# A change to a kernel

A Trainium2 kernel in Tile. Each change is traced through the code before it is run; then its result is given, and at the end why.

## The inputs

From the reference program:

~~~python
D_MODEL = 1024
BATCH = 1
SEQ = 512
DEPTH = 1
CHUNK = 64
ATT_HEADS = 8
HEAD_DIM = 64
ATT_WIDTH = ATT_HEADS * HEAD_DIM
LRU_WIDTH = D_MODEL - ATT_WIDTH
LRU_BLOCKS = 8
LRU_BLOCK_DIM = LRU_WIDTH // LRU_BLOCKS
CONV_WIDTH = 4
LRU_C = 8.0
Q_BLOCK = 128
N_GROUPS = 4
EXPERTS_PER_GROUP = 8
TOP_K_INNER = 2
D_EXPERT = 256
RMS_EPS = 1e-6
IN_SIZES = (ATT_WIDTH, ATT_WIDTH, ATT_WIDTH, ATT_HEADS, LRU_WIDTH, LRU_WIDTH)
IN_COLS = sum(IN_SIZES)
kernel_name = 'hymba_fox_rglru_hmoe_block'
_drawn_inputs = setup_inputs
def setup_inputs(seed: int = 0) -> dict:
    key = jax.random.key(seed)
    ks = jax.random.split(key, 24)
    nrm = jax.random.normal
    L, D, G, E, F = DEPTH, D_MODEL, N_GROUPS, EXPERTS_PER_GROUP, D_EXPERT
    a0 = jax.random.uniform(ks[10], (L, LRU_WIDTH), minval=0.9, maxval=0.999)
    sig = a0 ** (1.0 / LRU_C)
    lam = jnp.log(sig) - jnp.log1p(-sig)
    return {
        'x': nrm(ks[0], (BATCH, SEQ, D), jnp.float32),
        'mix_norm': 1.0 + 0.05 * nrm(ks[1], (L, D), jnp.float32),
        'w_in': nrm(ks[2], (L, D, IN_COLS), jnp.float32) * D ** -0.5,
        'b_forget': jnp.linspace(1.0, 6.0, ATT_HEADS, dtype=jnp.float32) + 0.1 * nrm(ks[3], (L, ATT_HEADS), jnp.float32),
        'conv_w': nrm(ks[4], (L, CONV_WIDTH, LRU_WIDTH), jnp.float32) * CONV_WIDTH ** -0.5,
        'conv_b': 0.02 * nrm(ks[5], (L, LRU_WIDTH), jnp.float32),
        'w_a': nrm(ks[6], (L, LRU_BLOCKS, LRU_BLOCK_DIM, LRU_BLOCK_DIM), jnp.float32) * LRU_BLOCK_DIM ** -0.5,
        'b_a': 0.02 * nrm(ks[7], (L, LRU_BLOCKS, LRU_BLOCK_DIM), jnp.float32),
        'w_x': nrm(ks[8], (L, LRU_BLOCKS, LRU_BLOCK_DIM, LRU_BLOCK_DIM), jnp.float32) * LRU_BLOCK_DIM ** -0.5,
        'b_x': 0.02 * nrm(ks[9], (L, LRU_BLOCKS, LRU_BLOCK_DIM), jnp.float32),
        'lru_lambda': lam,
        'w_out': nrm(ks[11], (L, D, D), jnp.float32) * D ** -0.5,
        'ffn_norm': 1.0 + 0.05 * nrm(ks[12], (L, D), jnp.float32),
        'w_group': nrm(ks[13], (L, D, G), jnp.float32) * D ** -0.5,
        'b_group': 0.01 * nrm(ks[14], (L, G), jnp.float32),
        'w_inner': nrm(ks[15], (L, G, D, E), jnp.float32) * D ** -0.5,
        'b_inner': 0.01 * nrm(ks[16], (L, G, E), jnp.float32),
        'w_gate': nrm(ks[17], (L, G, E, D, F), jnp.float32) * D ** -0.5,
        'w_up': nrm(ks[18], (L, G, E, D, F), jnp.float32) * D ** -0.5,
        'w_down': nrm(ks[19], (L, G, E, F, D), jnp.float32) * F ** -0.5,
        'final_norm': 1.0 + 0.05 * nrm(ks[20], (D,), jnp.float32),
    }
def setup_inputs(seed=0):
    import zlib
    import numpy as np
    out = dict(_drawn_inputs(seed))
    spreads = {}
    factors = {'b_a': 29.923, 'b_x': 6.488, 'b_group': 3.851, 'b_inner': 3.699}
    for name, (base, spread) in spreads.items():
        noise = np.random.default_rng([zlib.crc32(name.encode()), seed]).standard_normal(out[name].shape)
        drawn = base * np.exp(spread * noise) if base else spread * noise
        out[name] = __import__('jax').numpy.asarray(drawn.astype(out[name].dtype))
    for name, factor in factors.items():
        out[name] = (out[name] * factor).astype(out[name].dtype)
    return out
~~~

## The kernel

This version passes the check below. Parts that the changes do not touch are left out, as marked.

~~~python
from contextlib import ExitStack
import concourse.bass as bass
import concourse.tile as tile
from concourse import mybir
from concourse._compat import with_exitstack
from concourse.masks import make_identity
F32 = mybir.dt.float32
F32R = mybir.dt.float32r
BF16 = mybir.dt.bfloat16
F16 = mybir.dt.float16
I32 = mybir.dt.int32
AF = mybir.ActivationFunctionType
ALU = mybir.AluOpType
AX = mybir.AxisListType
PSUM = bass.MemoryType.PSUM
P = 128
D = 1024
T = 512
NT = T // P
KT = D // P
NH = 8
DH = 64
NG = 4
EG = 8
NE = NG * EG
NS = NE - EG
F = 256
CAP = 32
EPS = 1e-6
H2S = 2.0 ** 16
CS = 2.0 ** 15
C1 = 2.0 ** 11
NRING = 12
SLOT = 2080
NRING_M = 4
NRING_B = 2
# ... lines 37 to 43 stand in the diff
                 w_out, ffn_norm, w_group, b_group, w_inner, b_inner, w_gate, w_up, w_down, final_norm, out):
    nc = tc.nc
    def pool(name, bufs=1, **kw):
        return tc.alloc_tile_pool(name=name, bufs=bufs, reuse_waits="tile", **kw)
    pinned = [0]
    def pin(ins, level=1):
        if pinned[0] >= level:
            tc.keep_in_program_order(ins)
        return ins
    def mm(out_, lhsT, rhs, start, stop):
        pin(nc.tensor.matmul(out=out_, lhsT=lhsT, rhs=rhs, start=start, stop=stop))
    def mm3(out_, lhs, rhs, start, stop):
        (ah, al), (bh, bl) = lhs, rhs
        mm(out_, ah, bh, start, False)
        mm(out_, ah, bl, False, False)
        mm(out_, al, bh, False, stop)
    def tr(out_, in_, n=P):
        pin(nc.tensor.transpose(out=out_, in_=in_, identity=ident[0:n, 0:n]))
    def tt(out_, a, b, op):
        return pin(nc.vector.tensor_tensor(out=out_, in0=a, in1=b, op=op), 2)
    def ts(out_, a, s1, op0, s2=None, op1=ALU.bypass):
        pin(nc.vector.tensor_scalar(out=out_, in0=a, scalar1=s1, scalar2=s2, op0=op0, op1=op1), 2)
    def stt(out_, a, s, b, op0, op1):
        pin(nc.vector.scalar_tensor_tensor(out=out_, in0=a, scalar=s, in1=b, op0=op0, op1=op1), 2)
    def tt_copy(out_, a):
        pin(nc.vector.tensor_copy(out=out_, in_=a), 2)
    def act(out_, in_, func, **kw):
        pin(nc.scalar.activation(out=out_, in_=in_, func=func, **kw), 2)
    def split(hi, lo, src, eng=None):
        act(hi, src, AF.Copy)
        if eng is None:
            return tt(lo, src, hi.bitcast(F32), ALU.subtract)
        return eng.tensor_tensor(out=lo, in0=src, in1=hi.bitcast(F32), op=ALU.subtract)
    def load(out_, in_):
        return tc.keep_in_program_order(nc.sync.dma_start(out=out_, in_=in_))
    def newton(y, t, v):
        tt(t, y, y, ALU.mult)
        stt(t, t, -0.5, v, ALU.mult, ALU.mult)
        stt(y, t, 1.5, y, ALU.add, ALU.mult)
    def rsqrt(ssq, seed_act):
        shape = list(ssq.shape)
        v, y, t = (work.tile(shape, F32, name=f"rs_{i}", tag=f"rs_{i}{shape[1]}", bufs=2) for i in range(3))
        ts(v, ssq, 1.0 / D, ALU.mult, EPS, ALU.add)
        if seed_act:
            act(y, ssq, AF.Sqrt, scale=1.0 / D, bias=eps[:, 0:1])
            nc.vector.reciprocal(out=y, in_=y)
            newton(y, t, v)
        else:
            ts(y.bitcast(I32), v.bitcast(I32), -0.5, ALU.mult, float(0x5F3759DF), ALU.add)
            for _ in range(3):
                newton(y, t, v)
        return y
    def log1p_half(e, tag):
        shape = list(e.shape)
        s, s2, a = (work.tile(shape, F32, name=f"lp_{i}", tag=f"{tag}{i}") for i in range(3))
        ts(s, e, 2.0, ALU.add)
        nc.vector.reciprocal(out=s, in_=s)
# ... lines 101 to 107 left out
    def bc(ap, shape, axis):
        return ap.unsqueeze(axis).broadcast_to(list(shape))
    keep = pool("keep")
    small = pool("small", bufs=2)
    hold = pool("hold", bufs=3)
    work = pool("work")
    ring = pool("ring", bufs=NRING, side="right")
    attn = pool("attn", side="right")
    ps = pool("ps", space=PSUM)
    def psum(tag):
        return ps.tile([P, 512], F32, name="ps_" + tag, tag=tag, bufs={"mm": 2, "tr": 2, "lg": 3, "pv": 1}[tag])
    def slot(dt=F32):
        return ring.tile([P, SLOT], dt, name="slot", tag="slot")
# ... lines 121 to 124 left out
    def w4(name, shape=None, dt=F32):
        return work.tile(shape or [P, D], dt, name=name, tag="w4", bufs=2)
    def w2(name, shape=None, dt=F32):
        return work.tile(shape or [P, T], dt, name=name, tag="w2", bufs=6)
    def hold8():
        return hold.tile([P, 2048], F32R, name="hold8", tag="hold8")
    xs = keep.tile([P, NT, D], F32, name="xs")
# ... lines 132 to 159 left out
    ident = keep.tile([P, P], F32, name="ident")
# ... lines 161 to 167 left out
    def norm_x(t):
# ... lines 169 to 171 left out
        inv = rsqrt(ssq, True)
# ... lines 173 to 176 left out
    def transpose_h(t, h):
        for kk in range(2):
            pt = psum("tr")
# ... lines 180 to 216 left out
    for r0, n, src in ((0, 16, conv_w[0].rearrange("w (c p) -> (w c) p", p=P)),
                       (16, 4, conv_b[0].rearrange("(c p) -> c p", p=P)),
                       (20, 4, b_a[0].rearrange("(c b) j -> c (b j)", b=2)),
                       (24, 4, b_x[0].rearrange("(c b) j -> c (b j)", b=2)),
                       (28, 4, lru_lambda[0].rearrange("(c p) -> c p", p=P))):
# ... lines 222 to 256 left out
    iota1 = keep.tile([P, CAP], F16, name="iota1")
    nc.gpsimd.tensor_copy(out=iota1, in_=iota_f)
    before = work.tile([P, EG, EG], BF16, name="before")
# ... lines 260 to 289 left out
    def run(gen):
        for _ in gen:
            pass
# ... lines 293 to 318 left out
        act(ti_, ti_, AF.Sqrt, scale=0.25)
# ... lines 320 to 331 left out
        act(g2, g2, AF.Tanh, scale=0.7978845608028654)
# ... lines 333 to 348 left out
    pt = psum("tr")
# ... lines 350 to 355 left out
    act(el, el, AF.Exp, scale=-1.0)
# ... lines 357 to 374 left out
    lf = work.tile([P, NT, NH], F32, name="lf", bufs=1)
# ... lines 376 to 379 left out
        act(ef, ef, AF.Exp, scale=-1.0)
# ... lines 381 to 383 left out
    def cumulate():
        pc = psum("lg")
# ... lines 386 to 391 left out
    def cumulate_q():
        pt = psum("tr")
# ... lines 394 to 418 left out
        for kk in range(2):
# ... lines 420 to 461 left out
    def logits(qb, hd):
# ... lines 463 to 474 left out
        nc.vector.reduce_max(out=nb, in_=pl[:, 0:n], axis=AX.X, negate=True)
        ts(nb, nb, c1, ALU.subtract, c1, ALU.add)
        pe = w2("pe")
        act(pe[:, 0:n], pl[:, 0:n], AF.Exp, bias=nb[:, 0:1], accum_out=sm)
        return pe, sm
    def normalize(qb, pe, sm):
        n = (qb + 1) * P
        nc.vector.reciprocal(out=sm, in_=sm)
        ts(pe[:, 0:n], pe[:, 0:n], sm[:, 0:1], ALU.mult)
    def transpose_p(qb, pe):
        n = (qb + 1) * P
        pt = psum("tr")
        for kt in range(qb + 1):
            tr(pt[:, kt * P:(kt + 1) * P], pe[:, kt * P:(kt + 1) * P])
        pT = w2("pT")
        act(pT[:, 0:n], pt[:, 0:n], AF.Copy)
        return pT
    pvs, oTs = {}, {}
    def weigh(qb, hp, pTs):
        if hp == 0:
            pvs[qb] = psum("pv")
        pv = pvs[qb]
        for kt in range(qb + 1):
            for hh in range(2):
                hd = hp * 2 + hh
                mm(pv[hh * DH:(hh + 1) * DH, hp * P:(hp + 1) * P], vv[:, kt, hd * DH:(hd + 1) * DH],
                   pTs[hh][:, kt * P:(kt + 1) * P], kt == 0, kt == qb)
        if hp == 3:
            oT = work.tile([P, 2, 4, P], F32R, name="oT", bufs=1)
            oTs[qb] = [oT[:, i] for i in range(2)]
            split(oTs[qb][0], oTs[qb][1], pv.rearrange("p (c t) -> p c t", t=P))
    def fill_att(qb):
        for n in range(2):
            yield from out_unit(lambda k: [o[:, k, :] for o in oTs[qb]], wa[n], qb, n)
    lg = work.tile([P, NT, NG + NE], F32, name="lg")
    pos1 = keep.tile([P, NT, NG, EG], F16, name="pos1")
    c16 = keep.tile([P, NT, NG, 3, EG], F16, name="c16")
    over = small.tile([P, 2], F32, name="over", bufs=1)
    cnt = [small.tile([P, NS], F32, name=f"cnt{i}", bufs=1) for i in range(2)]
    h2h, h2l, moe = [], [], []
    def fill_router(t):
        ssq = work.tile([P, 1], F32, name="ssq", bufs=2)
        x_kp = xs[:, t, :].rearrange("t (p k) -> t k p", k=KT)
        h2T = w4("h2T", [P, KT, P])
        act(h2T.rearrange("p k t -> p (k t)"), xs[:, t, :], AF.Square, accum_out=ssq)
        for kk in range(2):
            pt = psum("tr")
            for k in range(4):
                tr(pt[:, k * P:(k + 1) * P], x_kp[:, kk * 4 + k, :])
            if kk:
                act(h2T[:, 4:8, :], pt.rearrange("p (k t) -> p k t", t=P), AF.Copy)
            else:
                nc.vector.tensor_copy(out=h2T[:, 0:4, :], in_=pt.rearrange("p (k t) -> p k t", t=P))
        yield
        inv = rsqrt(ssq, False)
        yield
        pr = psum("tr")
        for k in range(KT):
# ... lines 533 to 539 stand in the diff
            h2h.extend([a[:, 0:D], a[:, D:]])
        if t == 0:
            c = hold.tile([P, 4 * D], F16, name="h2l", tag="hold8")
            h2l.extend([c[:, i * D:(i + 1) * D] for i in range(4)])
# ... lines 544 to 561 stand in the diff
        tt(c[:, :, :, 0], c[:, :, :, 0], bc(before[:, 0:n, 0:n], sh, 1), ALU.mult)
        pin(nc.vector.reduce_sum(out=r, in_=c.rearrange("p t e i f -> p t e (i f)"), axis=AX.X), 2)
    def route(hf):
# ... lines 565 to 586 stand in the diff
        mm(pr[:, 0:NE], stri, mf[:, 0, :], True, True)
        mm(pr[:, NE:2 * NE], onesb, mf[:, 0, :], True, False)
        mm(pr[:, NE:2 * NE], stri, mf[:, 1, :], False, True)
        pn = pr[:, 2 * NE:2 * NE + NS]
        mm(pn, onesb, mf[:, 0, EG:], True, False)
        mm(pn, onesb, mf[:, 1, EG:], False, True)
        if hf:
            tt(cnt[1], pn, cnt[0], ALU.add)
        else:
            tt_copy(cnt[0], pn)
        stt(pos1[:, tl], pr[:, 0:2 * NE].rearrange("p (t g e) -> p t g e", t=2, g=NG), 1.0, msk, ALU.add, ALU.mult)
# ... lines 598 to 621 stand in the diff
        stt(o1, o1, C1, cp[:, :, 1], ALU.mult, ALU.subtract)
        ts(cp[:, :, 2], o1, C1, ALU.mult)
        sh = [P, 2, NG, 3 * EG]
        tt(c16[:, tl].rearrange("p t g i e -> p t g (i e)"), bc(go, sh, 3),
           bc(cp.rearrange("p t i e -> p t (i e)"), sh, 2), ALU.mult)
        yield
    flex, urgent = [fill_gate(), fill_lru()], []
    def fill(units, n):
        while n and units:
            try:
                next(units[0])
                n -= 1
            except StopIteration:
                units.pop(0)
    def after(qb):
        yield from fill_att(qb)
        while lru_parts[0] < 8 + 2 * (qb + 1):
            fill(flex, 1)
        yield from fill_router(qb)
        if qb % 2:
            yield from route(qb // 2)
    items = [(qb, hd) for qb in range(NT) for hd in range(NH)]
    st = {}
    pairs = [(qb, hp) for qb in range(NT) for hp in range(4)]
    stage_q(*pairs[0])
    for i in range(len(items) + 3):
        if i >= PIN_FROM:
            pinned[0] = 1
# ... lines 650 to 655 left out
        if 0 <= i - 2 < len(items):
            st[i - 2].append(transpose_p(items[i - 2][0], st[i - 2][0]))
        if 0 <= i - 3 < len(items):
# ... lines 659 to 661 left out
            if hd == NH - 1 and qb < NT - 1:
                urgent.append(after(qb))
# ... lines 664 to 668 left out
    moe.append(pool("moe", bufs=2, side="right"))
    ident16 = moe[0].tile([P, P], F16, name="ident16", bufs=1)
    nc.gpsimd.tensor_copy(out=ident16, in_=ident)
    slotid = []
    bdm = moe[0].tile([P, 3, 4], F32, name="bdm", bufs=1)
    for i in range(3):
        nc.gpsimd.memset(bdm[:, i], 0.5 / CS / C1 ** i)
    affine(bdm, ALU.is_ge, 0.0, 0, [[0, 3], [-CAP, 4]], 1)
    affine(bdm, ALU.is_ge, 0.0, CAP - 1, [[0, 3], [CAP, 4]], -1)
# ... lines 678 to 680 left out
    slotid.append(moe[0].tile([P, NS // 4], F32, name="slotid", bufs=1))
# ... lines 682 to 685 left out
    ring_b = []
    def pst(tag):
        return psum({"gu": "mm", "gz": "lg", "y": "tr", "tr": "pv"}[tag])
    n_chunk = [0]
    first_load = []
    def chunk():
        i = n_chunk[0] % (NRING + NRING_M + NRING_B)
        n_chunk[0] += 1
        if i >= NRING + NRING_M:
            return ring_b[0].tile([P, 2048], F32, name="slot_b", tag="slot_b", bufs=NRING_B)
        if 8 <= i < 8 + NRING_M:
            return moe[0].tile([P, 2048], F32, name="slot_m", tag="slot_m", bufs=NRING_M)
# ... lines 698 to 700 left out
    def first_rank(g):
        return 0 if g == LIGHT else g * EG
# ... lines 703 to 705 left out
    def experts(g, q):
        if g == 0:
            return [slice(q * 4 + e, q * 4 + e + 1) for e in range(4)]
        r0 = first_rank(g) + q * 4
        lds, vals = nc.values_load_multi_w_load_instructions(
            ids[0][0:1, r0:r0 + 4], engines=[mybir.EngineType.SP], min_val=EG, max_val=NE - 1,
            skip_runtime_bounds_check_because="the ranks of the experts are a permutation, whatever the tokens")
        for ld in lds:
            tc.keep_in_program_order(ld)
        return [bass.ds(v, 1) for v in vals]
    def load_gate_up(ex, kc=2):
        gu = [[None] * 4 for _ in range(KT)]
        ec = 4 // kc
        for k in range(0, KT, kc):
            for e in range(0, 4, ec):
                w = chunk().rearrange("p (e u k f) -> p e u k f", e=ec, u=2, k=kc)
                for e2 in range(ec):
                    for u, src in ((0, wg_v), (1, wu_v)):
                        ld = load(w[:, e2, u], src[ex[e + e2]].rearrange("o p k f -> (o p) k f")[:, k:k + kc])
                        if not first_load:
                            first_load.append(ld)
                            tc.add_manual_dep(ld.ins, last_split[-1].ins.name,
                                              mybir.DependencyInfo(mybir.DependencyClass.NoSync,
                                                                   mybir.DependencyReason.SCHED_ONLY),
                                              reason="the slots go to the output weights first")
                for k2 in range(kc):
                    for e2 in range(ec):
                        gu[k + k2][e + e2] = w[:, e2, :, k2]
        return gu
    def load_down(ex, halves=False):
        dn = [[[], []] for _ in range(2)]
        if halves:
            for n in range(2):
                for j in range(2):
                    w = chunk().rearrange("p (e d) -> p e d", e=4)
                    for e in range(4):
                        load(w[:, e], wd_v[ex[e]].rearrange("o r d -> (o r) d")[j * P:(j + 1) * P, n * 512:(n + 1) * 512])
                        dn[n][j].append(w[:, e])
            return dn
        for j in range(2):
            for e in range(0, 4, 2):
                w = chunk().rearrange("p (e d) -> p e d", e=2)
                for e2 in range(2):
                    load(w[:, e2], wd_v[ex[e + e2]].rearrange("o r d -> (o r) d")[j * P:(j + 1) * P])
                    for n in range(2):
                        dn[n][j].append(w[:, e2, n * 512:(n + 1) * 512])
        return dn
    posp, rank1 = [], []
    def sort_parts():
        def y_tile(i, shape, dt):
            return ring_b[0].tile(shape, dt, name=f"srt{i}", tag=f"y{i}", bufs=2)
        io = iota1[:, 0:NS]
        sq2 = [P, NS, NS]
        key = y_tile(0, [P, NS], F32)
        cmp_ = y_tile(1, sq2, F16)
        stt(key, cnt[1], float(CAP), io, ALU.mult, ALU.add)
        tt(cmp_, bc(key, sq2, 1), bc(key, sq2, 2), ALU.is_le)
        rank1.append(moe[0].tile([P, NS], F32, name="rank1", bufs=1))
        pin(nc.vector.reduce_sum(out=rank1[0], in_=cmp_, axis=AX.X), 2)
        yield
        oh = y_tile(1, sq2, F16)
        tt(oh, bc(rank1[0], sq2, 1), bc(io, sq2, 2), ALU.is_equal)
        ex = y_tile(0, sq2, F16)
        tt(ex[0:1], oh[0:1], bc(io[0:1], [1, NS, NS], 1), ALU.mult)
        ids.append(moe[0].tile([1, NS], I32, name="ids", bufs=1))
        idf = moe[0].tile([1, NS], F32, name="idf", tag="cj", bufs=1)
        pin(nc.vector.reduce_sum(out=idf, in_=ex[0:1], axis=AX.X), 2)
        ts(ids[0], idf, float(EG - 1), ALU.add)
        yield
        light = cnt[0]
        stt(light, rank1[0], float(EG), cnt[0], ALU.is_le, ALU.mult)
        p1 = pos1.rearrange("p t g e -> p t (g e)")[:, :, EG:]
        more = y_tile(0, [P, 2, NS], F16)
        stt(more, p1[:, 2:4], 0.0, bc(light, [P, 2, NS], 1), ALU.is_gt, ALU.mult)
        tt(p1[:, 2:4], p1[:, 2:4], more, ALU.add)
        for hf in range(2):
# ... lines 782 to 794 stand in the diff
        parts = gather_parts(g, hf)
# ... lines 796 to 802 stand in the diff
            s_[h] = moe[0].tile([P, 2, EG, CAP], F32R, name=f"s{h}", bufs=1)
            s16[h] = moe[0].tile([P, 2, EG, CAP], F16, name=f"s16{h}", bufs=1)
            for t in range(2):
                tt(s16[h][:, t], bc(iota1, [P, EG, CAP], 1), bc(place_of(g, 2 * h + t), [P, EG, CAP], 2), ALU.is_equal)
            for t in range(2):
                act(s_[h][:, t], s16[h][:, t], AF.Copy)
        yield s16
        xt = (ring_b if hf else moe)[0].tile([P, KT, EG, CAP], F32, name=f"xg{hf}", bufs=1)
        yield xt
# ... lines 812 to 824 stand in the diff
                tt(dst, src, bc(g8s[:, kk * 2:kk * 2 + 2], [P, 2, 256], 2), ALU.mult)
            yield
    def gate_up(pg, xt, gu, q, ks):
        for k in ks:
            for e in range(4):
                mm(pg[e * CAP:(e + 1) * CAP, :], xt[:, k, q * 4 + e, :],
                   gu[k][e], k == 0, k == KT - 1)
    def places(g, q, hfs, s16):
        n = NS * 3 if g else 12
        pt = pst("gz")
        pc = pst("tr")[:, 0:n] if len(hfs) > 1 else pt[:, 2 * P:2 * P + n]
        sq = [(2 * h + t, s16[h][:, t, q * 4:q * 4 + 4, :].rearrange("p e c -> p (e c)")) for h in hfs for t in range(2)]
        rows = [slice(e * CAP, (e + 1) * CAP) for e in range(4)]
        for i, (t, v) in enumerate(sq):
            for r in rows:
                mm(pt[r, i * P:(i + 1) * P], v[:, r], ident16, True, True)
        for i, (t, v) in enumerate(sq):
            c = c16[:, t, 1:].rearrange("p g i e -> p (g i e)") if g else c16[:, t, 0, :, q * 4:q * 4 + 4]
            for r in rows:
                mm(pc[r], v[:, r], c, i == 0, i == len(sq) - 1)
        sT = {}
        for i, h in enumerate(hfs):
            sT[h] = ring_b[0].tile([P, 2, P], F32R, name=f"sT{h}", bufs=1)
            act(sT[h], pt[:, 2 * i * P:2 * (i + 1) * P].rearrange("p (t s) -> p t s", t=2), AF.Copy)
        cw = moe[0].tile([P, 1], F32, name=f"cw{hfs[0]}")
        if g:
            sh = [P, NG - 1, 3, EG]
            cj = moe[0].tile(sh, F32, name="cj", bufs=1)
            r0 = first_rank(g) + q * 4
            for i in range(3):
                stt(cj[:, :, i], rank1[0].rearrange("p (g e) -> p g e", e=EG), slotid[0][:, r0 // 4:r0 // 4 + 1],
                    pc.rearrange("p (g i e) -> p g i e", i=3, e=EG)[:, :, i], ALU.is_equal, ALU.mult)
            cs = moe[0].tile([P, 3], F32, name="cs", bufs=1)
            nc.vector.reduce_sum(out=cs, in_=cj.rearrange("p g i e -> p i g e"), axis=AX.XY)
            tt(cs, cs, sc3, ALU.mult)
            nc.vector.reduce_sum(out=cw, in_=cs, axis=AX.X)
        else:
            cj = moe[0].tile([P, 3, 4], F32, name="cj", bufs=1)
            tt(cj, pc.rearrange("p (i e) -> p i e", i=3), bdm, ALU.mult)
            nc.vector.reduce_sum(out=cw, in_=cj, axis=AX.XY)
        return sT, cw
    def hidden(pg, cw):
        hg = moe[0].tile([P, F], F32, name="hg", bufs=1)
        act(hg, pg[:, 0:F], AF.Tanh, scale=0.5)
        stt(hg, hg, 1.0, pg[:, 0:F], ALU.add, ALU.mult)
        stt(hg, pg[:, F:2 * F], cw[:, 0:1], hg, ALU.mult, ALU.mult)
        return hg
    def hidden_T(hg, pt=None, c0=0):
        pt = pst("tr") if pt is None else pt
        for j in range(2):
            for e in range(4):
                mm(pt[e * CAP:(e + 1) * CAP, c0 + j * P:c0 + (j + 1) * P],
                   hg[:, j * P + e * CAP:j * P + (e + 1) * CAP], ident, True, True)
        hgT = moe[0].tile([P, 2, P], F32, name="hgT")
        tt_copy(hgT, pt[:, c0:c0 + 2 * P].rearrange("p (j s) -> p j s", j=2))
        return hgT
    def down_mm(py, hgT, dn, n, js=(0, 1)):
        for j in js:
            for e in range(4):
                mm(py[e * CAP:(e + 1) * CAP, :], hgT[:, j, e * CAP:(e + 1) * CAP], dn[n][j][e], j == 0, j == 1)
        return py
    def split_y(py):
        y = [ring_b[0].tile([P, 512], F32R, name=f"y{i}", bufs=2) for i in range(2)]
        split(y[0], y[1], py)
        return y
    def down(hgT, dn, n):
        return split_y(down_mm(pst("y"), hgT, dn, n))
    def scatter_to(pz, y, sT, start=True):
        for t in range(2):
            for i in range(2):
                mm(pz[t], sT[:, t, :], y[i], start and i == 0, i == 1)
    def scatter_mm(y, sT):
        pz = [pst("gz") for _ in range(2)]
        scatter_to(pz, y, sT)
        return pz
    def scatter_add(pz, t, n):
        sl = xs[:, t, n * 512:(n + 1) * 512]
        tt(sl, sl, pz, ALU.add)
    def scatter(y, sT, hf, n):
        pz = scatter_mm(y, sT)
        for t in range(2):
            scatter_add(pz[t], 2 * hf + t, n)
    out_v = out[0].rearrange("(t p) d -> p t d", p=P)
    def square_out(t, n, src):
        sl = slice(n * 512, (n + 1) * 512)
        act(yo[t][:, sl], src, AF.Square, accum_out=sso[t // 2][:, n, t % 2:t % 2 + 1])
        if n == 0:
            nc.gpsimd.tensor_tensor(out=yo[t][:, sl], in0=src, in1=gfin[:, sl], op=ALU.mult)
    def write_out(t, n, i1, src):
        sl = slice(n * 512, (n + 1) * 512)
        if n == 0:
            act(yo[t][:, sl], yo[t][:, sl], AF.Copy, scale=i1[:, t % 2:t % 2 + 1])
        else:
            stt(yo[t][:, sl], src, i1[:, t % 2:t % 2 + 1], gfin[:, sl], ALU.mult, ALU.mult)
        nc.sync.dma_start(out=out_v[:, t, sl], in_=yo[t][:, sl])
    fin = []
    def rsqrt_parts(hf):
        v, y, t = (fin[0][:, 4 + 3 * hf + i] for i in range(3))
        tt(t, sso[hf][:, 0], sso[hf][:, 1], ALU.add)
        act(y, t, AF.Sqrt, scale=1.0 / D, bias=eps[:, 0:1])
        ts(v, t, 1.0 / D, ALU.mult, EPS, ALU.add)
        yield y
        pin(nc.vector.reciprocal(out=y, in_=y), 2)
        yield
        tt(t, y, y, ALU.mult)
        yield
        stt(t, t, -0.5, v, ALU.mult, ALU.mult)
        yield
        stt(y, t, 1.5, y, ALU.add, ALU.mult)
# ... lines 934 to 940 stand in the diff
    r3 = fill_router(3)
    pg0 = pst("gu")
    next(g00)
    next(g00)
    next(r3)
    next(g00)
# ... lines 947 to 972 stand in the diff
        else:
            gu0(int(o[0]), int(o[1]))
    pinned[0] = 1
    held = []
    for i, (g, q) in enumerate(quads[:-1]):
        light = g == LIGHT
        pgs = [pg0, pg1] if i == 0 else [pst("gu") for _ in range(1 if light else 2)]
        def gu_k(hf, ks):
            gate_up(pgs[hf], sx[g, hf][1], gus[i], q, ks)
        def load_next():
            ex = experts(*quads[i + 1])
            gus[i + 1] = load_gate_up(ex, 4)
            dns[i + 1] = load_down(ex, i + 2 == len(quads))
        if light:
            gu_k(0, [0])
            held.pop()()
            gu_k(0, range(1, 5))
            sT, cw = places(g, q, (0, 1), sx[g, 0][0])
            gu_k(0, range(5, KT))
            hgT = hidden_T(hidden(pgs[0], cw))
            load_next()
            y0 = down(hgT, dns[i], 0)
            y1 = down(hgT, dns[i], 1)
            for hf in range(2):
                scatter(y0, sT[hf], hf, 0)
            def rest(y=y1, sT=sT):
                for hf in range(2):
                    scatter(y, sT[hf], hf, 1)
            held.append(rest)
            continue
        st_ = [sx[g, hf][0] for hf in range(2)]
        if i:
            for k in range(4):
                for hf in range(2):
# ... lines 1007 to 1012 stand in the diff
        gu_k(1, range(4, KT - 1))
        hgT0 = hidden_T(hg0)
        gu_k(1, [KT - 1])
        sT1, cw1 = places(g, q, (1,), st_[1])
        hg1 = hidden(pgs[1], cw1)
        load_next()
        if q == 1:
            sx[g + 1, 0] = gather(g + 1, 0)
        y00 = down(hgT0, dns[i], 0)
        hgT1 = hidden_T(hg1)
        y01 = down(hgT0, dns[i], 1)
        py10 = down_mm(pst("y"), hgT1, dns[i], 0)
        scatter(y00, sT0[0], 0, 0)
        scatter(y01, sT0[0], 0, 1)
        if q == 1 and g + 1 != LIGHT:
            sx[g + 1, 1] = gather(g + 1, 1)
        y10 = split_y(py10)
        y11 = down(hgT1, dns[i], 1)
        def rest(y10=y10, y11=y11, sT=sT1[1]):
            scatter(y10, sT, 1, 0)
            scatter(y11, sT, 1, 1)
# ... lines 1034 to 1043 stand in the diff
        if k == 0:
# ... lines 1045 to 1052 stand in the diff
    fin.append(moe[0].tile([P, 10, 2], F32, name="fin", tag="rank1", bufs=1))
    sso = [fin[0][:, 2 * hf:2 * hf + 2] for hf in range(2)]
    pinned[0] = 2
# ... lines 1056 to 1104 stand in the diff
        pps = pool("pps", bufs=2, space=PSUM)
        h2T = [slot()[:, 0:4 * T].rearrange("p (k t) -> p k t", t=T) for _ in range(2)]
        for t in range(NT):
            hf_ = slot()[:, 0:D].rearrange("p (k d) -> p k d", d=P)
            tt(hf_, kd(h2h[t]).bitcast(F32), kd(h2l[t]), ALU.add)
            for k in range(KT):
                pt = pps.tile([P, 512], F32, name="pt")
                tr(pt[:, 0:P], hf_[:, k, :])
                ts(h2T[k // 4][:, k % 4, t * P:(t + 1) * P], pt[:, 0:P], g8s[:, k:k + 1], ALU.mult)
        wj_v = w_down[0].rearrange("g e (j p) d -> (g e) p j d", p=P)
        ov_v = slot()[:, 0:NT * NE].rearrange("p (t e) -> p t e", e=NE)
        c_v = [c16[:, :, :, i, :].rearrange("p t g e -> p (t g) e") for i in range(3)]
        ov3 = ov_v.rearrange("p t (g e) -> p (t g) e", e=EG)
        ts(ov3, c_v[2], 1.0 / C1, ALU.mult)
        for i in (1, 0):
            tt(ov3, ov3, c_v[i], ALU.add)
            ts(ov3, ov3, 1.0 / (C1 if i else CS), ALU.mult)
        stt(ov3, pos1.rearrange("p t g e -> p (t g) e"), float(CAP), ov3, ALU.is_gt, ALU.mult)
        w = [slot()[:, 0:2048].rearrange("p (k f) -> p k f", f=F) for _ in range(2)]
        wdn = slot()[:, 0:2048].rearrange("p (j d) -> p j d", d=D)
        hT_ = slot()[:, 0:2 * T].rearrange("p (j t) -> p j t", t=T)
        with tc.For_i(0, NE, 1) as e:
            for dst, src in ((w[0], wg_v), (w[1], wu_v), (wdn, wj_v)):
                nc.sync.dma_start(out=dst, in_=src[bass.ds(e, 1)].rearrange("o p a b -> (o p) a b"))
            for j in range(2):
                pp = [pps.tile([P, 512], F32, name=f"pp{i}", bufs=1) for i in range(2)]
                for i in range(2):
                    for k in range(KT):
                        mm(pp[i], w[i][:, k, j * P:(j + 1) * P], h2T[k // 4][:, k % 4, :], k == 0, k == KT - 1)
                act(hT_[:, j, :], pp[0], AF.Tanh, scale=0.5)
                stt(hT_[:, j, :], hT_[:, j, :], 1.0, pp[0], ALU.add, ALU.mult)
                stt(hT_[:, j, :], pp[1], 0.5, hT_[:, j, :], ALU.mult, ALU.mult)
            for t in range(NT):
                for n in range(2):
                    py = pps.tile([P, 512], F32, name="pyd")
                    for j in range(2):
                        mm(py, hT_[:, j, t * P:(t + 1) * P], wdn[:, j, n * 512:(n + 1) * 512], j == 0, j == 1)
                    sl = xs[:, t, n * 512:(n + 1) * 512]
                    stt(sl, py, ov_v[:, t, bass.ds(e, 1)], sl, ALU.mult, ALU.add)
        gfin = slot()[:, 0:D]
        nc.sync.dma_start(out=gfin, in_=final_norm.partition_broadcast(P))
        for hf in range(2):
            for t in range(2 * hf, 2 * hf + 2):
                for n in range(2):
                    square_out(t, n, xs[:, t, n * 512:(n + 1) * 512])
            nn = rsqrt_parts(hf)
            ii = next(nn)
            run(nn)
            for t in range(2 * hf, 2 * hf + 2):
                for n in range(2):
                    write_out(t, n, ii, xs[:, t, n * 512:(n + 1) * 512])
        pps.release()
    ring_b[0].release()
    moe[0].release()
    ring.release()
    for p_ in (hold, small, keep):
# ... lines 1161 to 1163 left out
_OUT = ((1, T, D), 'float32')
def kernel(**inputs):
# ... lines 1166 to 1174 left out
    shape, dtype = _OUT
# ... lines 1176 to 1180 left out
~~~

## The check

Each version is built for the chip and then run in the instruction-level simulator with its race detector on. The run must end, and the outputs must be finite and agree with the reference within bounds. A version can fail by a data race, a semaphore race, a deadlock, NaN or inf, wrong values, a read of memory that it has not written, or a refusal by the build. The simulator fills memory that was never written with NaN and refuses most reads of bytes that still belong to an earlier tile. Tile gives a tile its slot at its first write; tiles of one tag take their slots in the order in which the code first writes them, while other ready work may be reordered; a deadlock over slots is found when the kernel is built.

## Change 1, to the kernel above

~~~diff
--- before.py
+++ after.py
@@ -37,7 +37,7 @@
 FLEX = "22222213311010010100010001034021512"
 URGENT = "00010000000212103031111211002103020"
 PIN_FROM = 28
-FIRST = "00 01 02 03 rank 04 05 weights sort gather sort 06 10 11 gather sort 12 gather sort 07 13 gather sort"
+FIRST = "00 01 02 03 04 05 rank 06 07 gather gather 10 11 sort gather 12 13 weights gather"
 LOG1P = [1.0 / (2 * k + 1) for k in range(1, 8)]
 @with_exitstack
 def block_kernel(ctx, tc, x, mix_norm, w_in, b_forget, conv_w, conv_b, w_a, b_a, w_x, b_x, lru_lambda,
@@ -533,7 +533,7 @@
             mm(pr[:, 0:NG + NE], h2T[:, k, :], wr[:, k, :], k == 0, k == KT - 1)
         stt(lg[:, t, :], pr[:, 0:NG + NE], inv[:, 0:1], br, ALU.mult, ALU.add)
         yield
-        invs = work.tile([P, 1], F32, name="invs", bufs=2)
+        invs = (moe[0] if t == 3 else work).tile([P, 1], F32, name="invs", bufs=1 if t == 3 else 2)
         ts(invs, inv, H2S, ALU.mult)
         if t % 2 == 0:
             a = hold8()
@@ -544,18 +544,13 @@
         hi, lo = kd(h2h[t]), kd(h2l[t])
         act(hi, x_kp, AF.Copy, scale=invs[:, 0:1])
         if t == 3:
-            v = kd(w4("h2s"))
-            act(v, x_kp, AF.Copy, scale=invs[:, 0:1])
-            nc.gpsimd.tensor_tensor(out=lo, in0=v, in1=hi.bitcast(F32), op=ALU.subtract)
-        else:
-            stt(lo, x_kp, invs[:, 0:1], hi.bitcast(F32), ALU.mult, ALU.subtract)
+            yield
+        stt(lo, x_kp, invs[:, 0:1], hi.bitcast(F32), ALU.mult, ALU.subtract)
         yield
     def kd(ap):
         return ap.rearrange("p (k d) -> p k d", d=P)
-    def rt(n, name, tag=None):
-        return work.tile([P, 2, n], F32, name=name, tag=tag or name, bufs=1)
-    def ranks(r, v, n):
-        c = work.tile([P, 2, n, 2, n], BF16, name="cmp", tag="si", bufs=1)
+    def ranks(r, v, n, two_bytes):
+        c = two_bytes([P, 2, n, 2, n], BF16, "cmp")
         sh = [P, 2, n, n]
         for i, op in ((0, ALU.is_equal), (1, ALU.is_gt)):
             tt(c[:, :, :, i], bc(v, sh, 2), bc(v, sh, 3), op)
@@ -565,22 +560,35 @@
         tl = slice(2 * hf, 2 * hf + 2)
         s4d = [P, 2, NG, EG]
         lgg = lg[:, tl, 0:NG]
-        go = rt(NG, "go")
-        il, o1, o2 = (rt(EG, name, f"lf{i}") for i, name in enumerate(("il", "o1", "o2")))
-        mg, m1, m2, gw = (rt(1, name) for name in ("mg", "m1", "m2", "gw"))
-        ranks(go, lgg, NG)
-        yield
-        si = work.tile(s4d, F32, name="si", bufs=1)
+        def two_bytes(shape, dt, name):
+            if hf:
+                return moe[0].tile(shape, dt, name=name, tag="hgT", bufs=2)
+            return work.tile(shape, dt, name=name, tag="msk" if name == "msk" else "si", bufs=1)
+        small_ = moe[0].tile([P, 136], F32, name="rt", tag="hg", bufs=1) if hf else work.tile([P, 136], F32, name="rt", bufs=1)
+        at = [0]
+        def rt(n):
+            at[0] += 2 * n
+            return small_[:, at[0] - 2 * n:at[0]].rearrange("p (t n) -> p t n", t=2)
+        go = rt(NG)
+        il, o1, o2 = (rt(EG) for _ in range(3))
+        mg, m1, m2, gw = (rt(1) for _ in range(4))
+        eg = rt(NG)
+        si = rt(NE).rearrange("p t (g e) -> p t g e", e=EG)
+        ranks(go, lgg, NG, two_bytes)
+        yield
         for t in range(2):
             stt(si[:, t], bc(go[:, t], [P, NG, EG], 2), 0.0,
                 lg[:, 2 * hf + t, NG:].rearrange("p (g e) -> p g e", e=EG), ALU.is_equal, ALU.mult)
         pin(nc.vector.reduce_sum(out=il, in_=si.rearrange("p t g e -> p t e g"), axis=AX.X), 2)
         ts(go, go, 0.0, ALU.is_equal)
-        ranks(o1, il, EG)
-        yield
-        msk = work.tile(s4d, BF16, name="msk", bufs=1)
+        ranks(o1, il, EG, two_bytes)
+        yield
+        msk = two_bytes(s4d, BF16, "msk")
         for t in range(2):
             stt(msk[:, t], bc(o1[:, t], [P, NG, EG], 1), 2.0, bc(go[:, t], [P, NG, EG], 2), ALU.is_lt, ALU.mult)
+        pin(nc.vector.reduce_max(out=mg, in_=lgg, axis=AX.X), 2)
+        tt(eg, lgg, mg.broadcast_to([P, 2, NG]), ALU.subtract)
+        act(eg, eg, AF.Exp)
         yield
         pr = psum("tr")
         mf = msk.rearrange("p t g e -> p t (g e)")
@@ -598,24 +606,20 @@
         yield
         ts(o2, o1, 1.0, ALU.is_equal)
         ts(o1, o1, 0.0, ALU.is_equal)
-        nc.vector.reduce_max(out=m1, in_=il, axis=AX.X)
+        pin(nc.vector.reduce_max(out=m1, in_=il, axis=AX.X), 2)
         tt(il, il, o2, ALU.mult)
-        nc.vector.reduce_sum(out=m2, in_=il, axis=AX.X)
-        nc.vector.reduce_max(out=mg, in_=lgg, axis=AX.X)
-        eg = rt(NG, "eg")
-        tt(eg, lgg, mg.broadcast_to([P, 2, NG]), ALU.subtract)
-        act(eg, eg, AF.Exp)
-        nc.vector.reduce_sum(out=gw, in_=eg, axis=AX.X)
+        pin(nc.vector.reduce_sum(out=m2, in_=il, axis=AX.X), 2)
+        pin(nc.vector.reduce_sum(out=gw, in_=eg, axis=AX.X), 2)
         tt(m2, m2, m1, ALU.subtract)
         act(m2, m2, AF.Exp)
         ts(m1, m2, 1.0, ALU.add)
         tt(m1, m1, gw, ALU.mult)
-        nc.vector.reciprocal(out=m1, in_=m1)
+        pin(nc.vector.reciprocal(out=m1, in_=m1), 2)
         tt(m2, m2, m1, ALU.mult)
         tt(o1, o1, m1.broadcast_to([P, 2, EG]), ALU.mult)
         tt(o2, o2, m2.broadcast_to([P, 2, EG]), ALU.mult)
         tt(o1, o1, o2, ALU.add)
-        cp = work.tile([P, 2, 3, EG], F16, name="cp", tag="si", bufs=1)
+        cp = two_bytes([P, 2, 3, EG], F16, "cp")
         ts(cp[:, :, 0], o1, CS, ALU.mult)
         stt(o1, o1, CS, cp[:, :, 0], ALU.mult, ALU.subtract)
         ts(cp[:, :, 1], o1, C1, ALU.mult)
@@ -782,13 +786,16 @@
             nc.vector.reduce_max(out=over[:, hf:hf + 1], in_=pos1[:, 2 * hf:2 * hf + 2].rearrange("p t g e -> p (t g e)"),
                                  axis=AX.X)
         posp.append(moe[0].tile([P, NT, NS], F16, name="posp", bufs=1))
-        for r0 in range(0, NS, EG):
-            sh = [P, NT, EG, NS]
-            v = y_tile(0, sh, F16)
-            tt(v, bc(p1, sh, 2), bc(oh[:, r0:r0 + EG], sh, 1), ALU.mult)
-            with nc.allow_low_precision(reason="one number of a sum isn't zero"):
-                pin(nc.vector.reduce_sum(out=posp[0][:, :, r0:r0 + EG], in_=v, axis=AX.X), 2)
-            yield
+        yield
+    def sort_places(g):
+        r0 = first_rank(g)
+        t_ = ring_b[0].tile([P, 5, EG, NS], F16, name="sp", tag="y0", bufs=2)
+        sh = [P, NT, EG, NS]
+        p1 = pos1.rearrange("p t g e -> p t (g e)")[:, :, EG:]
+        tt(t_[:, 0], bc(rank1[0], [P, EG, NS], 1), bc(iota1[:, r0:r0 + EG], [P, EG, NS], 2), ALU.is_equal)
+        tt(t_[:, 1:], bc(p1, sh, 2), bc(t_[:, 0], sh, 1), ALU.mult)
+        with nc.allow_low_precision(reason="one number of a sum isn't zero"):
+            pin(nc.vector.reduce_sum(out=posp[0][:, :, r0:r0 + EG], in_=t_[:, 1:], axis=AX.X), 2)
     def place_of(g, t):
         return pos1[:, t, 0] if g == 0 else posp[0][:, t, first_rank(g):first_rank(g) + EG]
     def gather(g, hf):
@@ -796,7 +803,7 @@
         got = next(parts), next(parts)
         run(parts)
         return got
-    def gather_parts(g, hf):
+    def gather_parts(g, hf, by_act=False):
         hfs = (0, 1) if g == LIGHT else (hf,)
         s16, s_ = {}, {}
         for h in hfs:
@@ -812,13 +819,13 @@
         for kk in range(4):
             pg = pst("gz")
             for k in range(2):
-                terms = [(h, t, i) for h in hfs for t in range(2) for i in range(2)]
+                terms = [(h, t, i) for h in hfs for t in range(2) for i in ((0, 1), (1, 0))[t]]
                 for h, t, i in terms:
                     mm(pg[:, k * 256:(k + 1) * 256], kd((h2l, h2h)[i][2 * h + t])[:, kk * 2 + k, :],
                        (s16, s_)[i][h][:, t].rearrange("p e c -> p (e c)"), (h, t, i) == terms[0], (h, t, i) == terms[-1])
             dst = xt[:, kk * 2:kk * 2 + 2].rearrange("p k e c -> p k (e c)")
             src = pg.rearrange("p (k s) -> p k s", k=2)
-            if kk % 2:
+            if kk % 2 or by_act:
                 for k in range(2):
                     act(dst[:, k], src[:, k], AF.Copy, scale=g8s[:, kk * 2 + k:kk * 2 + k + 1])
             else:
@@ -934,7 +941,7 @@
         yield
     pinned[0] = 1
     gus, dns = {}, {}
-    gus[0] = load_gate_up(experts(0, 0), 4)
+    gus[0] = load_gate_up(experts(0, 0), 2)
     run(fill_att(3))
     g00 = gather_parts(0, 0)
     sx = {(0, 0): (next(g00), next(g00))}
@@ -947,26 +954,29 @@
     next(r3)
     next(g00)
     next(r3)
+    pinned[0] = 2
     r1 = route(1)
+    next(r3)
     for _ in range(3):
         next(r1)
-    run(r3)
     pg1 = pst("gu")
     def gu0(hf, *ks):
         gate_up((pg0, pg1)[hf], sx[0, hf][1], gus[0], 0, ks)
-    g01 = gather_parts(0, 1)
+    g01 = gather_parts(0, 1, True)
     for o in FIRST.split():
         if o == "rank":
             next(r1)
             s01 = next(g01)
-        elif o == "weights":
-            run(r1)
+            run(r3)
             work.release()
             ring_b.append(pool("ring_b"))
             dns[0] = load_down(experts(0, 0))
             sx[0, 1] = s01, next(g01)
+        elif o == "weights":
+            run(r1)
+        elif o == "sort":
             srt = sort_parts()
-        elif o == "sort":
+            next(srt)
             next(srt)
         elif o == "gather":
             next(g01)
@@ -1007,6 +1017,19 @@
                     gu_k(hf, [k])
                 if k == 0:
                     held.pop()()
+            if i == 1:
+                run(srt)
+                ovf = small.tile([P, 1], F32, name="ovf", bufs=1)
+                ones_ = small.tile([P, 1], F32, name="ones_", bufs=1)
+                nc.vector.memset(ones_, 1.0)
+                tt(ovf, over[:, 0:1], over[:, 1:2], ALU.max)
+                ts(ovf, ovf, float(CAP), ALU.is_gt)
+                pt = pst("tr")
+                mm(pt[0:1, 0:1], ovf, ones_, True, True)
+                ovi = small.tile([1, 1], I32, name="ovi", bufs=1)
+                nc.vector.tensor_copy(out=ovi, in_=pt[0:1, 0:1])
+            if q == 1:
+                sort_places(g + 1)
             gu_k(0, range(4, KT))
         sT0, cw0 = places(g, q, (0,), st_[0])
         hg0 = hidden(pgs[0], cw0)
@@ -1034,10 +1057,6 @@
         held.append(rest)
     i, (g, q) = len(quads) - 1, quads[-1]
     h0, h1 = slice(0, 512), slice(512, D)
-    pz = []
-    def place_x(t, tag):
-        pz.append(psum(tag))
-        mm(pz[t], ident, xs[:, t, h1], True, False)
     pg = pst("gu")
     for k in range(KT):
         gate_up(pg, sx[g, 0][1], gus[i], q, [k])
@@ -1045,8 +1064,6 @@
             held.pop()()
         if k == 2:
             sT, cw = places(g, q, (0, 1), sx[g, 0][0])
-        if k >= 4:
-            place_x(k - 4, "pv" if k == 7 else "lg")
     gfin = ring_b[0].tile([P, D], F32, name="gfin", tag="xg1", bufs=1)
     nc.sync.dma_start(out=gfin, in_=final_norm.partition_broadcast(P))
     yo = [slot()[:, 0:D] for _ in range(NT)]
@@ -1056,49 +1073,46 @@
     hg = hidden(pg, cw)
     act(warm, eps, AF.Sqrt)
     hgT = hidden_T(hg, psum("tr"))
-    py = psum("mm")
-    down_mm(py, hgT, dns[i], 0, [0])
-    down_mm(py, hgT, dns[i], 0, [1])
-    y0 = split_y(py)
-    pa = [psum("mm"), psum("tr")]
+    py0 = psum("mm")
+    down_mm(py0, hgT, dns[i], 0, [0])
+    down_mm(py0, hgT, dns[i], 0, [1])
+    y0 = split_y(py0)
+    py1 = psum("tr")
+    down_mm(py1, hgT, dns[i], 1, [0])
+    pa, pb = ([psum("lg"), psum(tag)] for tag in ("lg", "mm"))
     scatter_to(pa, y0, sT[0])
     for t in range(2):
         scatter_add(pa[t], t, 0)
-    pb = [psum("mm"), psum("tr")]
     scatter_to(pb, y0, sT[1])
     for t in range(2):
         square_out(t, 0, xs[:, t, h0])
     for t in range(2):
         scatter_add(pb[t], 2 + t, 0)
+    down_mm(py1, hgT, dns[i], 1, [1])
+    y1 = split_y(py1)
     for t in range(2, 4):
         square_out(t, 0, xs[:, t, h0])
-    py = psum("mm")
-    down_mm(py, hgT, dns[i], 1, [0])
-    down_mm(py, hgT, dns[i], 1, [1])
-    y1 = split_y(py)
-    rs = [rsqrt_parts(hf) for hf in range(2)]
-    for hf in range(2):
-        scatter_to(pz[2 * hf:2 * hf + 2], y1, sT[hf], False)
-        for t in range(2 * hf, 2 * hf + 2):
-            square_out(t, 1, pz[t])
-    for hf in range(2):
-        inv = next(rs[hf])
-        run(rs[hf])
-        for t in range(2 * hf, 2 * hf + 2):
-            write_out(t, 1, inv, pz[t])
-            write_out(t, 0, inv, None)
+    pc, pd = ([psum("lg"), psum(tag)] for tag in ("mm", "tr"))
+    scatter_to(pc, y1, sT[0])
+    scatter_to(pd, y1, sT[1])
+    n0, n1 = (rsqrt_parts(hf) for hf in range(2))
+    for t in range(2):
+        scatter_add(pc[t], t, 1)
+        square_out(t, 1, xs[:, t, h1])
+    for t in range(2):
+        scatter_add(pd[t], 2 + t, 1)
+    i0 = next(n0)
+    run(n0)
+    for t in range(2, 4):
+        square_out(t, 1, xs[:, t, h1])
+    write_out(0, 1, i0, xs[:, 0, h1])
+    i1 = next(n1)
+    run(n1)
     for t in range(NT):
-        act(xs[:, t, h1], pz[t], AF.Copy)
+        if t:
+            write_out(t, 1, (i0, i1)[t // 2], xs[:, t, h1])
+        write_out(t, 0, (i0, i1)[t // 2], None)
     pinned[0] = 0
-    ovf = small.tile([P, 1], F32, name="ovf", bufs=1)
-    ones_ = small.tile([P, 1], F32, name="ones_", bufs=1)
-    nc.vector.memset(ones_, 1.0)
-    tt(ovf, over[:, 0:1], over[:, 1:2], ALU.max)
-    ts(ovf, ovf, float(CAP), ALU.is_gt)
-    pt = pst("tr")
-    mm(pt[0:1, 0:1], ovf, ones_, True, True)
-    ovi = small.tile([1, 1], I32, name="ovi", bufs=1)
-    nc.vector.tensor_copy(out=ovi, in_=pt[0:1, 0:1])
     ps.release()
     n_over = nc.values_load(ovi[0:1, 0:1], min_val=0, max_val=P)
     with tc.If(n_over > 0):
~~~

### Trace

1. Hunks in order.
   - FIRST is reordered.
   - fill_router(3): `invs` comes from moe, a yield is added, and `lo` is made by a vector `stt`, with no `h2s`.
   - route: its small tiles become views of one [P,136] tile (moe tag "hg" or work tag "rt"). Two-byte tiles use moe tag "hgT" or work tags "si" and "msk". The group maximum and exp move earlier, and reductions are pinned.
   - sort_parts loses its posp loop; `sort_places(g)` takes over (ring_b tag "y0").
   - gather_parts: term order and `by_act`.
   - gus[0] uses kc=2, pinned level 2 starts earlier, and `rank` releases work.
   - Iteration i=1 runs the rest of srt and the overflow test; q==1 calls sort_places.
   - Tail: place_x goes, and new PSUM tiles pa, pb, pc, pd and py1 appear.

2. FIRST counts. hf 0 gets k=0..7 and hf 1 gets k=0..3. Iteration 0 skips `if i:` and adds `gu_k(1, range(4, KT - 1))` and `gu_k(1, [KT - 1])`, so each k runs once. g01 has six yields: s16, xt and four kk. `rank` takes two and the four "gather" tokens take four. "10 11" needs k 0..1, made by the first gather, and "12 13" needs k 2..3, made by the second; both gathers stand earlier. The counts agree.

3. r3. The unchanged lines call it three times: transposes, inv, lg. The new `next(r3)` runs `ts(invs, inv, H2S, ALU.mult)` and the `hi` activation, then stops at the added yield. `run(r3)` under `rank` writes `lo` before any "gather" reads h2l[3]. The `lo` form is the one already printed for t<3: one SBUF scalar, fp32 inputs, F16 output.

4. Does anything traced after the moved `work.release()` still use work? lg and `before` are work tiles. route(1) reads lg in `ranks(go, lgg...)`, in the `si` stt, and now in `reduce_max(out=mg...)` and `tt(eg, lgg, ...)`. All stand before its third yield, so the three calls before FIRST cover them; `before` is last read in the second. The fourth call, at `rank`, covers the matmuls and pos1, still ahead of the release. What `run(r1)` executes at "weights" touches go, il, o1, o2, m1, m2, gw and eg (in the moe tile), cp (moe) and c16 (keep). `stt(lo...)` uses xs, the moe invs, and hi; its `run(r3)` also precedes the release. The moved `reduce_max(out=mg...)` and `tt(eg, lgg, ...)`, with the moe views, are what close this suspicion.

5. Views of small_. Widths: go 8, il/o1/o2 48, four scalars 8, eg 8, si 64, which sum to 136 columns. Every view is written before it is read: go by `ranks`, si by the two stt, il by the sum, o1 by `ranks`, mg and eg before the third yield, o2, m1, m2 and gw in the last part. No NaN is read.

6. Slots of the shared moe tags. "hgT" has 2 slots of 1024 bytes. cmp (512) takes A, the second cmp takes B, msk (128) takes A once the go sum is done, and cp (96) takes B. msk ends at the pos1 stt, cp at the c16 write. The first hgT follows FIRST, so no slot waits on a later instruction. "hg" is 1024 bytes with 1 slot: small_ needs 544 and ends in `run(r1)`, before `hidden`. bufs values match: `hg` says 1, and `hgT` takes the pool's 2. In work, three cmp/cp tiles pass in turn through "si", each ending before the next is written.

7. Space. moe gains one [P,1]. work gains 544 bytes for "rt" and loses go, eg and four pairs; the lf tags stay with the log1p tiles if they share them. Growth is a few hundred bytes, and the full total cannot be formed because much of the pool's contents is left out. ring_b's `sp` is 5*8*24*2 = 1920 bytes against the y0 slot of 2048, so it adds nothing.

8. sort. The first `next(srt)` gives rank1, the second gives ids. cnt[1] is written in the `rank` call, before "sort". `experts(1, 0)` is first called from load_next in i=1, after ids. In i=1, `run(srt)` changes p1, computes `over` and allocates posp before `sort_places(1)`.

9. Does every posp slice exist before place_of? Quads with q==1 outside LIGHT call sort_places(g+1) before gather(g+1, ...). Taking quads in group order with LIGHT last, as `sx[g + 1, 0] = gather(g + 1, 0)` and `first_rank` imply, i=1, 3, 5 write columns 8:16, 16:24 and 0:8. `t_[:, 0]` is [P,8,24], `t_[:, 1:]` is [P,4,8,24], and the reduction gives [P,4,8]. The one-hot equals the old `oh[:, r0:r0+EG]`. The F16 sum stands in allow_low_precision.

10. Slots of y0 in i=1. `more` and `sp` follow y10 and y11 of i=0, whose readers are in `held.pop()()` at k==0, earlier in PE order. The overflow matmul takes the single "pv" bank; its earlier user, hidden_T of i=0, was copied out, and the next user follows the ovi copy. No cycle is found. ovi is a function-scope name, so `values_load` later finds it.

11. Gather order. terms become (t0 lo, t0 hi, t1 hi, t1 lo). The first tuple alone starts and the last alone stops; both halves of the bank are sequential groups. The Trainium skill's PSUM page says `first_mm` clears bits, not data, so the finished k=0 half survives k=1's start. `by_act` uses the existing scaled activation, legal from PSUM.

12. kc=2: ec=2, four k steps by two e steps, 8 chunks of 2*2*2*256 = 2048 elements. The chunk number stays 8, so dns[0] still takes slot_m indices 8..11. Each gu entry is w[:, e2, :, k2], shape [P,2,256], as gate_up expects.

13. Tail banks. mm: pg, py0, then pb[1] after `hidden` read pg, then pc[1] after py0's split. tr: the hidden_T bank, py1, then pd[1] in the first one, after hgT is copied. lg: pa[0], pa[1], pb[0], then pc[0] and pd[0] after the scatter_adds of pa. Each release stands earlier in pinned order on DVE or ACT, so level 2 makes no wait on a later instruction. py1 stays open across other matmuls, but in its own bank, so its bits are untouched.

14. Tail values. xs h1 receives pc and pd by scatter_add, replacing the identity seed, and the overflow branch then reads complete xs without the removed copy. squares for t=0,1 in both halves precede `next(n0)`; those for t=2,3 precede `next(n1)`. `write_out(0, 1)` plus the loop cover all eight halves.

15. Weighing. The riskiest access is route(1) finishing after work is released; `tt(eg, lgg, ...)` before the third yield and the moe views close it. The remaining doubt is the unformed work-pool total and unseen lines. The forecast is a pass.

Verdict before the run: it passes the check (chance of passing: 83 in 100).

### Result

The version passed the check. It also gave the right result on a Trainium2 chip.

## Why change 1 passed

A near version deadlocked:

~~~text
DeadlockException: Deadlock detected!
Tile srt0_2997 (needed by I-2998, InstTensorScalarPtr from kernel.py::67) is waiting for a slot of tag 'y0' of pool 'ring_b' (bufs=2); all of that tag's slots are held by y0_2977, y0_2990.
Tile slot_3184 (needed by I-3185, InstDMACopy from kernel.py::78) is waiting for a slot of tag 'slot' (without tag= or offset=, a tile's tag is its name) of pool 'ring' (bufs=12); all of that tag's slots are held by slot_2879, slot_2882, slot_2885, slot_2888, slot_2897, slot_2900, slot_2903, slot_2906, slot_2909, slot_2912, slot_3166, slot_3169.
If the tiles on a line above must be live at the same time, raise bufs= for their tag or give some of them another tag.
[cut]
~~~

From that version to this one:

~~~diff
--- before.py
+++ after.py
@@ -1012,15 +1012,4 @@
             continue
         st_ = [sx[g, hf][0] for hf in range(2)]
-        if i == 1:
-            run(srt)
-            ovf = small.tile([P, 1], F32, name="ovf", bufs=1)
-            ones_ = small.tile([P, 1], F32, name="ones_", bufs=1)
-            nc.vector.memset(ones_, 1.0)
-            tt(ovf, over[:, 0:1], over[:, 1:2], ALU.max)
-            ts(ovf, ovf, float(CAP), ALU.is_gt)
-            pt = pst("tr")
-            mm(pt[0:1, 0:1], ovf, ones_, True, True)
-            ovi = small.tile([1, 1], I32, name="ovi", bufs=1)
-            nc.vector.tensor_copy(out=ovi, in_=pt[0:1, 0:1])
         if i:
             for k in range(4):
@@ -1029,4 +1018,17 @@
                 if k == 0:
                     held.pop()()
+            if i == 1:
+                run(srt)
+                ovf = small.tile([P, 1], F32, name="ovf", bufs=1)
+                ones_ = small.tile([P, 1], F32, name="ones_", bufs=1)
+                nc.vector.memset(ones_, 1.0)
+                tt(ovf, over[:, 0:1], over[:, 1:2], ALU.max)
+                ts(ovf, ovf, float(CAP), ALU.is_gt)
+                pt = pst("tr")
+                mm(pt[0:1, 0:1], ovf, ones_, True, True)
+                ovi = small.tile([1, 1], I32, name="ovi", bufs=1)
+                nc.vector.tensor_copy(out=ovi, in_=pt[0:1, 0:1])
+            if q == 1:
+                sort_places(g + 1)
             gu_k(0, range(4, KT))
         sT0, cw0 = places(g, q, (0,), st_[0])
@@ -1039,5 +1041,4 @@
         load_next()
         if q == 1:
-            sort_places(g + 1)
             sx[g + 1, 0] = gather(g + 1, 0)
         y00 = down(hgT0, dns[i], 0)
~~~

The easiest place to break is iteration `i == 1`, where `run(srt)` first writes `more`, a tile of tag "y0" with two slots.

Those slots hold the first tiles of `y10` and `y11` of iteration 0 (`split_y` puts its second tiles under tag "y1"). Their last readers are the scatter matmuls in the held `rest`. The passing code runs `held.pop()()` at `k == 0`, before `run(srt)`.

The near version puts the whole `i == 1` block ahead of that loop. The message has `srt0_2997`, needed by an InstTensorScalarPtr (likely the `stt` of `more`), waiting while `y0_2977` and `y0_2990` hold the tag (likely `y10` and `y11`).

The code closes the cycle through TensorE. `pinned[0] = 1` keeps matmuls in program order, so `mm(pt[0:1, 0:1], ovf, ones_, True, True)` precedes the scatters. It needs `over`, which needs the `p1` sum, which needs `more`. The slots free only after the scatters.

The ring line is likely a consequence: later loads wait for slots whose weights the blocked matmuls have not consumed. The message is cut there.

The deciding rule is slot reuse by tag, from code and message: when all of a tag's slots are held, the holders' last readers must not all stand, in pinned order, behind an instruction that needs the new tile. Moving `sort_places` alone was not run.

The trace in hindsight. Step 10 decided it: readers in `held.pop()()`, "earlier in PE order". It left out that the overflow matmul makes the order binding.

False: step 6, "cmp (512) takes A"; the first `cmp` has n = 4, so 2*4*2*4*2 = 128 bytes, and only the second is 512. Step 1, "new PSUM tiles pa, pb"; both stood before, on tags mm and tr.

Step 15 named the `work` release as riskiest; the near run points to "y0".

The pass settles step 7's unformed total and the tail slots of step 13. Steps 8 and 9 rest on the left-out order of `quads`, and step 7 on left-out tiles.

To carry over. When work that takes slots of a shared tag moves into a software-pipelined loop, check that the deferred readers of the old tiles are issued before any order-pinned matmul that depends on the new tile.
